# A layer of RWKV-style recurrence, differential attention and product-key expert lookup

A Trainium2 kernel in Tile, and a series of changes to it. Each change is traced through the code, then its result is given.

`body` takes 1024 tokens in two groups of 512. For each group `mix` computes the recurrent and attention branches and the output projection, and `pick` and `choose` select experts. The four blocks of the first group go through `peer`, which gathers expert rows with indirect DMA and sums them on the Vector engine. The last 512 tokens go through `gates`, which spreads their gate values over all experts, and `dense`, which runs over all experts with matmuls from operands split into high and low float32r parts. The eight PSUM banks are divided over the tags `zb`, `rb`, `ab` and `ob`. All semaphores and slot waits come from the traced reads and writes of tiles and scratch tensors, and scheduling happens when the whole kernel has been traced.

## The inputs

The reference program's inputs, by name, type and shape:

~~~text
x: float32 [1, 1024, 1024]
norm_mix_w: float32 [1, 1024]
w_in: float32 [1, 1024, 5376]
shift_mu: float32 [1, 1792]
w0: float32 [1, 512]
w2: float32 [1, 64, 512]
a0: float32 [1, 512]
a2: float32 [1, 64, 512]
g2: float32 [1, 128, 512]
k_k: float32 [1, 512]
k_a: float32 [1, 512]
r_k: float32 [1, 8, 64]
lnx_w: float32 [1, 512]
lnx_b: float32 [1, 512]
lam_q1: float32 [1, 64]
lam_k1: float32 [1, 64]
lam_q2: float32 [1, 64]
lam_k2: float32 [1, 64]
subln_w: float32 [1, 128]
proj_a: float32 [1, 512, 1024]
proj_b: float32 [1, 512, 1024]
w_out: float32 [1, 1024, 1024]
norm_ffn_w: float32 [1, 1024]
peer_wq: float32 [1, 1024, 2048]
peer_keys: float32 [1, 8, 2, 128, 128]
peer_u: float32 [1, 16384, 1024]
peer_v: float32 [1, 16384, 1024]
final_norm_w: float32 [1024]
~~~

## The kernel

This version passes the check below. Parts that the changes do not touch are left out, as marked.

~~~python
import math
from contextlib import ExitStack
import concourse.bass as bass
import concourse.tile as tile
from concourse import mybir
from concourse._compat import with_exitstack
F32 = mybir.dt.float32
F32R = mybir.dt.float32r
BF = mybir.dt.bfloat16
I32 = mybir.dt.int32
U32 = mybir.dt.uint32
AF = mybir.ActivationFunctionType
OP = mybir.AluOpType
AX = mybir.AxisListType
PSUM = bass.MemoryType.PSUM
P = 128
D = 1024
T = 1024
NEG = -3.0e38
CDEC = math.exp(-0.5)
CH = 64
GROUPS = [(0, 512), (512, 512)]
NR = 16
NR2 = 4
NA = 10
N4 = 4
NU = 5
ND = 4
NB = 5
NW = 3
NRAW = 4
NVR = 6
NZ = 1
NE = 16
NG = (2, 3, 3, 8)
MV = (0, 3)
CHO = (1, 1, 1, 1, 0)
CHB = CH * (CH + 1)
CE = 4
CV = 2
NV = (8, 6)
@with_exitstack
def body(ctx: ExitStack, tc: tile.TileContext, ins, out, dbg=None):
    nc = tc.nc
    dbg = dbg or {}
    kp = ctx.enter_context(tc.tile_pool(name="kp", bufs=1))
    wp = ctx.enter_context(tc.tile_pool(name="wp", bufs=2))
    pp_ = ctx.enter_context(tc.tile_pool(name="pp", bufs=1))
    hp = ctx.enter_context(tc.tile_pool(name="hp", bufs=1))
    ps = ctx.enter_context(tc.tile_pool(name="ps", bufs=1, space=PSUM))
    mix_pool = tc.tile_pool(name="gp", bufs=1)
    gp = mix_pool.__enter__()
    def zbank(name):
        return ps.tile([P, 512], F32, name=name, tag="zb", bufs=2)
    def rbank(name):
        return ps.tile([P, 512], F32, name=name, tag="rb", bufs=3)
    def abank(name):
        return ps.tile([P, 512], F32, name=name, tag="ab", bufs=2)
    def obank(name):
        return ps.tile([P, 512], F32, name=name, tag="ob", bufs=1)
    def rt(name, dt=F32):
        return gp.tile([P, 512], dt, name=name, tag="rt", bufs=NR)
    def r2(name):
        return gp.tile([P, D], F32, name=name, tag="r2", bufs=NR2)
    def at(name, dt=F32):
        return hp.tile([P, 512], dt, name=name, tag="at", bufs=NA)
    def ht(name, tag):
        return hp.tile([P, 8, 512], F32R, name=name, tag=tag, bufs=1)
    def t4(name):
        return hp.tile([P, D], F32, name=name, tag="t4", bufs=N4)
    def tiny(name, n, bufs=2, dt=F32):
        return hp.tile([P, n], dt, name=name, bufs=bufs)
    def v4(ap):
        return ap.rearrange("p (a s) -> p a s", s=P)
    def show(name, ap, idx=None):
        if name in dbg:
            d = dbg[name]
            nc.sync.dma_start(d if idx is None else d[idx], ap)
    def const(name, shape, dt=F32):
        t = kp.tile(shape, dt, name=name)
        nc.sync.dma_start(t, ins[name])
        return t
    ident = const("ident", [P, P])
    pp = const("pp", [P, 14 + 4 * 7 + 1])
    mu = pp[:, 0:14]
# ... lines 86 to 99 left out
    iota = kp.tile([P, 256], BF, name="iota_b")
    nc.vector.tensor_copy(iota, iota_f)
    om = kp.tile([P, 14], F32, name="om")
    nc.vector.tensor_scalar(om, mu, -1.0, 1.0, op0=OP.mult, op1=OP.add)
    oka = kp.tile([P, 4], F32, name="oka")
    nc.vector.tensor_scalar(oka, kaw, -1.0, 1.0, op0=OP.mult, op1=OP.add)
    sub8 = kp.tile([P, 1], F32, name="sub8")
    nc.vector.tensor_scalar(sub8, subw, 0.8, None, op0=OP.mult)
    ones = kp.tile([P, 2], F32, name="ones")
    nc.vector.memset(ones, 1.0)
    lprod = kp.tile([64, 2], F32, name="lprod")
    nc.vector.tensor_tensor(lprod, lam4[:, 0:2], lam4[:, 2:4], op=OP.mult)
    lps = abank("lps")
    nc.tensor.matmul(lps[:, 0:2], ones[0:64, 0:1].to_broadcast([64, P]), lprod, start=True, stop=True)
    lamc = kp.tile([P, 2], F32, name="lamc")
    lex = kp.tile([P, 2], F32, name="lex")
# ... lines 116 to 119 left out
    carry = kp.tile([P, 14], F32, name="carry")
# ... lines 121 to 126 left out
    def wsplit(src):
        raw = wp.tile([P, 512], F32, name="wraw", bufs=NRAW)
        nc.sync.dma_start(raw, src)
        hi = wp.tile([P, 512], F32R, name="whi", bufs=NW)
        lo = wp.tile([P, 512], F32R, name="wlo", bufs=NW)
        nc.scalar.activation(hi, raw, AF.Copy)
        nc.vector.tensor_tensor(lo, raw, hi.bitcast(F32), op=OP.subtract)
        return hi, lo
    def wmul(o, src, xh, xl, n=8, step=1):
        w = []
        for k0 in range(0, n, step):
            ks = range(k0, k0 + step)
            for k in ks:
                if k % 4 == 0:
                    w.append(wsplit(src[k // 4]))
                hi = w[-1][0][:, (k % 4) * P:(k % 4 + 1) * P]
                nc.tensor.matmul(o, hi, xh(k), start=(k == 0), stop=False)
# ... lines 144 to 147 left out
    def split(src, hi, lo):
        nc.scalar.activation(hi, src, AF.Copy)
        nc.vector.tensor_tensor(lo, src, hi.bitcast(F32), op=OP.subtract)
    def mm3(o, ah, al, bh, bl, first, last):
        nc.tensor.matmul(o, ah, bh, start=first, stop=False)
        nc.tensor.matmul(o, ah, bl, start=False, stop=False)
        nc.tensor.matmul(o, al, bh, start=False, stop=last)
    def invroot(ssq, n, scale, eps, op1=OP.add, pool=None):
        w = (pool or hp).tile([P, 32], F32, name="rsw", bufs=2)
        x, y, t, xh = (w[:, 8 * i:8 * i + n] for i in range(4))
        nc.vector.tensor_scalar(x, ssq, scale, eps, op0=OP.mult, op1=op1)
        nc.vector.tensor_scalar(xh, x, -0.5, None, op0=OP.mult)
        nc.vector.tensor_single_scalar(y.bitcast(U32), x.bitcast(U32), 1, op=OP.logical_shift_right)
        nc.vector.tensor_scalar(y.bitcast(U32), y.bitcast(U32), -1.0, 1597463007.0, op0=OP.mult, op1=OP.add)
        for _ in range(3):
            nc.vector.tensor_tensor(t, y, y, op=OP.mult)
            nc.vector.tensor_tensor(t, t, xh, op=OP.mult)
            nc.vector.scalar_tensor_tensor(y, t, 1.5, y, op0=OP.add, op1=OP.mult)
        return y
    HALVES = (slice(0, 512), slice(512, D))
    def norm_w(name):
        w = [rt("nw") for _ in HALVES]
        for t, c in zip(w, HALVES):
            nc.sync.dma_start(t, ins[name][:, c].to_broadcast([P, 512]))
        return w
    def normed(src, w):
        xn = [rt("xn") for _ in HALVES]
        ssq = tiny("ssq", 2)
        for i in range(2):
            nc.scalar.activation(xn[i], src[i], AF.Square, accum_out=ssq[:, i:i + 1])
        nc.vector.tensor_tensor(ssq[:, 0:1], ssq[:, 0:1], ssq[:, 1:2], op=OP.add)
        r = invroot(ssq[:, 0:1], 1, 1.0 / D, 1e-6)
        for i in range(2):
            nc.vector.scalar_tensor_tensor(xn[i], src[i], r[:, 0:1], w[i], op0=OP.mult, op1=OP.mult)
        return xn
    def to_cols(xn, a, hi, lo):
        o = slice(a * P, (a + 1) * P)
        for i in range(2):
            b = abank("tr")
            for k in range(4):
                nc.tensor.transpose(b[:, k * P:(k + 1) * P], xn[i][:, k * P:(k + 1) * P], ident)
            ks = slice(4 * i, 4 * i + 4)
            nc.scalar.activation(hi[:, ks, o], v4(b), AF.Copy)
            nc.vector.tensor_tensor(lo[:, ks, o], v4(b), hi[:, ks, o].bitcast(F32), op=OP.subtract)
    def head_stats(sq, W, scale, eps, op1):
        n = W // P
        b = rbank("hs")
        for a in range(n):
            nc.tensor.matmul(b[:, 2 * a:2 * a + 2], sq[:, a * P:(a + 1) * P], blk[:, 63:65], start=True, stop=True)
# ... lines 197 to 204 left out
    def mix(gi, t0, W):
        TT = W // P
        NC = W // CH
# ... lines 208 to 217 left out
        def zt(ct):
            b = zbank("z")[:, :W]
            wmul(b, ins["w_in"][ct], lambda k: hh_[:, k, :W], lambda k: hl_[:, k, :W])
            return b
        def shifted(ct, name, bufs):
            b = zt(ct)
            z = gp.tile([P, 512], F32, name=name, bufs=bufs)[:, :W]
            nc.scalar.activation(z, b, AF.Copy, scale=om[:, ct:ct + 1])
            m = mu[:, ct:ct + 1]
            nc.vector.scalar_tensor_tensor(z[:, 1:W], b[:, 0:W - 1], m, z[:, 1:W], op0=OP.mult, op1=OP.add)
            nc.vector.scalar_tensor_tensor(z[:, 0:1], carry[:, ct:ct + 1], m, z[:, 0:1], op0=OP.mult, op1=OP.add)
            nc.vector.tensor_copy(carry[:, ct:ct + 1], b[:, W - 1:W])
            return z
        c3 = lambda ap: ap.rearrange("p (c s) -> p c s", s=CH)
        c4 = lambda ap: ap.rearrange("p (a c s) -> p a c s", c=2, s=CH)
        def rkv(h):
            return shifted(4 + h, "kz", NZ), shifted(h, "rz", NZ), shifted(8 + h, "vz", NZ)
        def rwkv(h, kz, rz, vz):
# ... lines 236 to 243 left out
            L = rt_("L")
# ... lines 245 to 251 left out
            Ep = gp.tile([P, 8, CH + 1], F32, name="Ep", bufs=1)[:, :NC, :]
# ... lines 253 to 256 left out
            G = tiny("G", 8, 2)[:, :NC]
            nc.vector.tensor_copy(G[:, :, None], Ep[:, :, CH:CH + 1])
            KR = r2("KR").rearrange("p (k c s) -> p k c s", k=2, s=CH)[:, :, :NC, :]
# ... lines 260 to 274 left out
            HC = (slice(0, 64), slice(64, P))
            QN = 2 * TT
            MBK = []
# ... lines 278 to 288 left out
            MB, MK = MBK
            def totok(name, f):
                b = rbank("tt")[:, :W]
                for a in range(TT):
                    nc.tensor.transpose(b[:, a * P:(a + 1) * P], f(a), ident)
                t = rt_(name)
                nc.scalar.activation(t, b, AF.Copy)
                return v4(t)
# ... lines 297 to 306 left out
            ab = gp.tile([64, 16, 16], F32, name="ab16", bufs=1)
            z = gp.tile([64, 16, 16], F32, name="z16", bufs=1)
            pr = gp.tile([64, 64], F32, name="pr16", bufs=2)
# ... lines 310 to 326 left out
            XT = qv(rt("XT"))
# ... lines 328 to 332 left out
            def each(name, l, r):
                b = qv(rbank(name))
                for q in range(QN):
                    for rs in HC:
                        nc.tensor.matmul(b[rs, q, :], l[rs, q, :], r(rs, q), start=True, stop=True)
                return b
            at_q = lambda t: lambda rs, q: t[rs, q, :]
            X = qv(rt("X"))
            nc.scalar.activation(X, each("xtr", XT, lambda rs, q: eyec[rs, :]), AF.Copy)
            for l in range(2):
                M = qv(rt("M"))
                nc.vector.tensor_tensor(M, MB[:, :, 0:CH], lvl[:, l:l + 1, :].to_broadcast([P, QN, CH]), op=OP.mult)
                Y = qv(rt("Y"))
# ... lines 346 to 349 left out
            def bytok(name, l, src, scale):
                b = rbank(name)[:, :W]
                for a in range(TT):
                    for hh in range(2):
                        for rs in HC:
                            nc.tensor.matmul(v4(b)[rs, a, HC[hh]], l[rs, hh * TT + a, 0:CH], src[rs, a, HC[hh]],
                                             start=True, stop=True)
                t = rt_(name)
                nc.scalar.activation(t, b, AF.Copy, scale=scale)
                return v4(t)
# ... lines 360 to 362 left out
            def byfeat(names, *terms):
                bs = [rbank(names) for _ in HC]
                o = [b[:, 0:TT * CH].rearrange("p (a s) -> p a s", s=CH) for b in bs]
                for a in range(TT):
                    for i, (l, r) in enumerate(terms):
                        for hh in range(2):
                            for par, rs in enumerate(HC):
                                nc.tensor.matmul(o[par][HC[hh], a, :], l[rs, a, HC[hh]], r(rs, a, hh),
                                                 start=(i == 0), stop=(i == len(terms) - 1))
                return o
# ... lines 373 to 390 left out
            S = states[h]
            for c in range(NC):
# ... lines 393 to 399 left out
                Sn = kp.tile([P, CH], F32, name=f"st{h}", tag=f"st{h}", bufs=2)
# ... lines 401 to 408 left out
                S = Sn
# ... lines 410 to 422 left out
        def att_in(h):
# ... lines 424 to 438 left out
            if t0 + W < T:
                nc.sync.dma_start(ins["k_s"][h, :, t0:t0 + W], kT)
                nc.sync.dma_start(ins["v_s"][h, :, t0:t0 + W], vn)
            return qT, kT, vn
        def attention(h, qT, kT, vn, fill):
            slope = 2.0 ** (-2 * (h + 1))
            segs = []
            if t0:
                ko, vo = at("ko")[:, :t0], at("vo")[:, :t0]
                nc.sync.dma_start(ko, ins["k_s"][h, :, 0:t0])
                nc.sync.dma_start(vo, ins["v_s"][h, :, 0:t0])
                segs.append((0, t0, ko, vo))
            segs.append((t0, t0 + W, kT, vn))
            bo = obank("oT")[:, :W]
            def scores(a):
                n = t0 + (a + 1) * P
                mx, pr = tiny("mx", 6), [t4("sc") for _ in range(2)]
                for j, (k0, k1, kk_, _) in enumerate(segs):
                    k1 = min(k1, n)
                    o0 = 896 - (n - P) + k0
                    bs = [abank("sc")[:, :k1 - k0] for _ in range(2)]
                    for c, b in enumerate(bs):
                        rs = slice(64 * c, 64 * c + 64)
                        nc.tensor.matmul(b, qT[rs, a * P:(a + 1) * P], kk_[rs, 0:k1 - k0], start=True, stop=True)
                    for c, b in enumerate(bs):
                        nc.vector.tensor_tensor_reduce(
                            out=pr[c][:, k0:k1], in0=b, in1=dist[:, o0:o0 + k1 - k0],
                            scale=slope, scalar=NEG if j == 0 else mx[:, c:c + 1],
                            op0=OP.add, op1=OP.max, accum_out=mx[:, 4 * j + c:4 * j + c + 1])
                return mx, pr
            def values(a, mx, pr):
                n = t0 + (a + 1) * P
                sm = tiny("sm", 2)
                m0 = 4 * (len(segs) - 1)
                nc.vector.tensor_scalar(mx[:, 2:4], mx[:, m0:m0 + 2], -1.0, None, op0=OP.mult)
                for c in range(2):
                    nc.scalar.activation(pr[c][:, :n], pr[c][:, :n], AF.Exp, bias=mx[:, 2 + c:3 + c],
                                         accum_out=sm[:, c:c + 1])
                nc.vector.reciprocal(sm, sm)
                nc.vector.tensor_tensor(sm, sm, lamc, op=OP.mult)
                if t0:
                    dg = at("dg")
                    for c in range(2):
                        nc.scalar.activation(dg[:, c * P:(c + 1) * P], ident, AF.Copy, scale=sm[:, c:c + 1])
                else:
                    nc.vector.tensor_scalar(pr[0][:, :n], pr[0][:, :n], sm[:, 0:1], None, op0=OP.mult)
                    nc.vector.scalar_tensor_tensor(pr[0][:, :n], pr[1][:, :n], sm[:, 1:2], pr[0][:, :n],
                                                   op0=OP.mult, op1=OP.add)
                for k0, k1, _, vv in segs:
                    k1 = min(k1, n)
                    b = abank("pT")[:, :k1 - k0]
                    for k in range(k0, k1, P):
                        o = b[:, k - k0:k - k0 + P]
                        if t0:
                            for c in range(2):
                                nc.tensor.matmul(o, pr[c][:, k:k + P], dg[:, c * P:(c + 1) * P],
                                                 start=(c == 0), stop=(c == 1))
                        else:
                            nc.tensor.transpose(o, pr[0][:, k:k + P], ident)
                    pT = at("pT")[:, :k1 - k0]
                    nc.scalar.activation(pT, b, AF.Copy)
                    for k in range(k0, k1, P):
                        s = slice(k - k0, k - k0 + P)
                        nc.tensor.matmul(bo[:, a * P:(a + 1) * P], vv[:, s], pT[:, s],
                                         start=(k == 0), stop=(k == n - P))
            nxt = scores(0)
            for a in range(TT):
                now, nxt = nxt, scores(a + 1) if a + 1 < TT else None
                fill()
                values(a, *now)
            oT = at("oT")[:, :W]
            nc.scalar.activation(oT, bo, AF.Copy)
            sq = at("sq")[:, :W]
            nc.scalar.activation(sq, oT, AF.Square)
            b = abank("hs")
            for a in range(TT):
                nc.tensor.matmul(b[:, 2 * a:2 * a + 2], sq[:, a * P:(a + 1) * P], ones, start=True, stop=True)
            r = invroot(b[:, 0:2 * TT:2], TT, 1.0 / 128, 1e-5)
            b = abank("hb")[:, :W]
            for a in range(TT):
                nc.tensor.transpose(b[:, a * P:(a + 1) * P], r[:, a:a + 1].to_broadcast([P, P]), ident)
            nc.vector.scalar_tensor_tensor(oT, oT, sub8, b, op0=OP.mult, op1=OP.mult)
            show("yab", oT, (4 + h, slice(None), slice(t0, t0 + W)))
            nc.sync.dma_start(ins["y_s"][gi, 4 + h, :, :W], oT)
        def gate_in(i):
            b = zt(26 + i)
            s = gp.tile([P, 512], F32, name="sgo", bufs=1)[:, :W]
            nc.scalar.activation(s, b, AF.Sigmoid)
            nc.sync.dma_start(ins["g_s"][gi, i, :, :W], s)
# ... lines 528 to 530 left out
        nc.scalar.activation(gl, gl, AF.Sigmoid)
        show("lora", lo_, (slice(None), slice(t0, t0 + W)))
        zz, q = rkv(0), att_in(0)
        yield
# ... lines 535 to 537 left out
            def fill():
                if left[0]:
                    left[0] -= 1
                    gate_in(next(order))
# ... lines 542 to 558 left out
        for d in range(8):
            m = []
            for i in range(2):
                sgm = at("sgm")[:, :W]
                nc.sync.dma_start(sgm, ins["g_s"][gi, 8 * i + d, :, :W])
                b = zbank("pj")[:, :W]
                wmul(b, ins["proj"][d, i:i + 1], lambda k: yh[4 * i + k], lambda k: yl[4 * i + k], 4)
                t = mg[d // 2][:, d % 2 * 512:d % 2 * 512 + W] if i == 0 else sgm
                nc.vector.tensor_tensor(t, sgm, b, op=OP.mult)
                m.append(t)
            nc.vector.tensor_tensor(m[0], m[0], m[1], op=OP.add)
            show("mrg", m[0], (d, slice(None), slice(t0, t0 + W)))
            mcat.append(m[0])
        mh, ml = [], []
        for m in mcat:
            mh.append(rt_("mh", F32R))
            ml.append(rt_("ml", F32R))
            split(m, mh[-1], ml[-1])
        fh, fl = ht("fh", "hh"), ht("fl", "hl")
        x1, nw = [], norm_w("nfw")
        for a in range(TT):
            x1.append(t4("x1"))
            nc.sync.dma_start(x1[a], ins["x"][t0 + a * P:t0 + (a + 1) * P, :])
        banks = [f("xo") for f in (zbank, zbank, rbank, rbank, rbank, abank, abank, obank)[:2 * TT]]
        for k in range(8):
            w = [wsplit(ins["w_out"][k, i]) for i in range(2)]
            for a in range(TT):
                o = slice(a * P, (a + 1) * P)
                for i in range(2):
                    mm3(banks[2 * a + i], mh[k][:, o], ml[k][:, o], *w[i], k == 0, k == 7)
        for a in range(TT):
            rows = slice(t0 + a * P, t0 + (a + 1) * P)
            xs = [x1[a][:, c] for c in HALVES]
            for i in range(2):
                nc.vector.tensor_tensor(xs[i], xs[i], banks[2 * a + i], op=OP.add)
            nc.sync.dma_start(ins["x1s"][rows, :], x1[a])
            show("x1", x1[a], t0 // P + a)
            hn = normed(xs, nw)
            if t0 + a * P < T - ND * P:
                for i, c in enumerate(HALVES):
                    nc.sync.dma_start(ins["hfs"][rows, c], hn[i])
            to_cols(hn, a, fh, fl)
        yield fh, fl
    def pick(t0, W, fh, fl):
        TT = W // P
        vi = [at("vi") for _ in range(TT)]
        v1 = [t[:, 0:256].rearrange("p (h c j) -> p h c j", h=8, c=2) for t in vi]
        i1 = [t[:, 256:512].bitcast(U32).rearrange("p (h c j) -> p h c j", h=8, c=2) for t in vi]
        for hc in range(16):
            h, c = hc // 2, hc % 2
            kt_ = wp.tile([P, P], F32, name="keyt", bufs=2)
            nc.sync.dma_start(kt_, ins["keysT"][hc])
            b = zbank("q")[:, :W]
            wmul(b, ins["wq"][hc], lambda k: fh[:, k, :W], lambda k: fl[:, k, :W])
            q = at("pq")[:, :W]
            nc.scalar.activation(q, b, AF.Copy)
            b = abank("s")[:, :W]
            for a in range(TT):
                nc.tensor.matmul(b[:, a * P:(a + 1) * P], q[:, a * P:(a + 1) * P], kt_, start=True, stop=True)
            s = at("psc")[:, :W]
            nc.scalar.activation(s, b, AF.Copy)
            for a in range(TT):
                sa = s[:, a * P:(a + 1) * P]
# ... lines 622 to 629 left out
    REG = [(0, 2, 16, 0), (2, 2, 8, 32), (4, 4, 4, 48), (8, 8, 2, 64)]
    NCAND = 80
    def choose(v1, i1, bi, last):
# ... lines 633 to 649 left out
        gate = pp_.tile([P, P], F32, name="gate", bufs=NB)
        g3 = gate.rearrange("p (h j) -> p h j", h=8)
        nc.vector.tensor_tensor(g3, vals, vals[:, :, 0:1].to_broadcast([P, 8, 16]), op=OP.subtract)
        nc.scalar.activation(gate, gate, AF.Exp)
        gsum = tiny("gsum", 8)
        nc.vector.tensor_reduce(gsum, g3, op=OP.add, axis=AX.X)
        nc.vector.reciprocal(gsum, gsum)
        nc.vector.tensor_tensor(g3, g3, gsum[:, :, None].to_broadcast([P, 8, 16]), op=OP.mult)
        d1, d2 = at("d1"), at("d2")
        pf, g1, h2, q = (d1[:, k * P:(k + 1) * P] for k in range(4))
        sh, ir = (d2[:, k * P:(k + 1) * P].bitcast(U32) for k in range(2))
        fi, fj = (d2[:, k * P:(k + 1) * P] for k in range(2, 4))
        nc.vector.tensor_copy(pf, cif)
        nc.vector.tensor_scalar(g1, pf, 32.0, None, op0=OP.is_ge)
        nc.vector.scalar_tensor_tensor(h2, pf, 48.0, g1, op0=OP.is_ge, op1=OP.add)
        nc.vector.scalar_tensor_tensor(q, pf, 64.0, h2, op0=OP.is_ge, op1=OP.add)
        nc.vector.tensor_scalar(sh, q, -1.0, 4.0, op0=OP.mult, op1=OP.add)
        nc.vector.tensor_tensor(ir, cif, sh, op=OP.logical_shift_right)
        nc.vector.tensor_copy(fi, ir)
        nc.vector.tensor_tensor(ir, ir, sh, op=OP.logical_shift_left)
        nc.vector.tensor_tensor(fj, pf, ir, op=OP.subtract)
        nc.vector.scalar_tensor_tensor(g1, h2, 2.5, g1, op0=OP.mult, op1=OP.add)
        nc.vector.scalar_tensor_tensor(g1, q, -4.0, g1, op0=OP.mult, op1=OP.add)
# ... lines 673 to 678 left out
        for c in range(2):
            oh = t4("oh").bitcast(BF).rearrange("p (h i s) -> p h i s", h=8, i=16)
            te = t4("te").bitcast(BF).rearrange("p (h i s) -> p h i s", h=8, i=16)
            nc.scalar.activation(te, tb[:, :, c, :][:, :, :, None].to_broadcast([P, 8, 16, 16]), AF.Copy)
            nc.vector.tensor_tensor(oh, ij[:, c * P:(c + 1) * P].rearrange("p (h s) -> p h s", h=8)[:, :, None, :]
                                    .to_broadcast([P, 8, 16, 16]),
                                    iota.rearrange("p (i s) -> p i s", i=16)[:, None].to_broadcast([P, 8, 16, 16]),
                                    op=OP.is_equal)
            nc.vector.tensor_tensor(oh, oh, te, op=OP.mult)
            for w in (8, 4, 2):
                nc.vector.tensor_tensor(oh[:, :, 0:w, :], oh[:, :, 0:w, :], oh[:, :, w:2 * w, :], op=OP.add)
            ec = ch[:, (4 + c) * P:(5 + c) * P]
            nc.vector.tensor_tensor(ec.rearrange("p (h s) -> p h s", h=8), oh[:, :, 0, :], oh[:, :, 1, :], op=OP.add)
            e.append(ec)
        if last:
            b = abank("sl")
            for k, src in enumerate((*e, gate)):
                nc.tensor.transpose(b[:, k * P:(k + 1) * P], src, ident)
            sl = at("sl")
            nc.scalar.activation(sl[:, 0:3 * P], b[:, 0:3 * P], AF.Copy)
            if "ids" not in dbg:
                return sl
        ids = pp_.tile([P, P], I32, name="ids", bufs=NB)
        nc.vector.scalar_tensor_tensor(ids, e[0], 128.0, e[1], op0=OP.mult, op1=OP.add)
        show("ids", ids, bi)
        show("gate", gate, bi)
        return sl if last else (ids, gate)
    def gather(src, ids, j):
        t = pp_.tile([P, D], F32, name="uv", bufs=NU)
        nc.gpsimd.indirect_dma_start(out=t, out_offset=None, in_=ins[src],
                                     in_offset=bass.IndirectOffsetOnAxis(ap=ids[:, j:j + 1], axis=0))
        return t
    def finish(acc, rows, pool, tag, bufs):
        ssq = pool.tile([P, 1], F32, name="ssqf", bufs=2)
        fnw = pool.tile([P, D], F32, name="fnw", tag=tag, bufs=bufs)
        nc.scalar.activation(fnw, acc, AF.Square, accum_out=ssq)
        nc.sync.dma_start(fnw, ins["fnw"].to_broadcast([P, D]))
        r = invroot(ssq, 1, 1.0 / D, 1e-6, pool=pool)
        nc.vector.scalar_tensor_tensor(acc, acc, r[:, 0:1], fnw, op0=OP.mult, op1=OP.mult)
        nc.sync.dma_start(out[rows, :], acc)
    def peer(bi, ids, gate):
        rows = slice(bi * P, (bi + 1) * P)
        act = pp_.tile([P, P], F32, name="act", bufs=2)
        hb = pp_.tile([P, D], F32, name="hb", tag="ha", bufs=2)
        nc.sync.dma_start(hb, ins["hfs"][rows, :])
        for j in range(P):
            u = gather("u", ids, j)
            nc.vector.scalar_tensor_tensor(u, u, 1.0, hb, op0=OP.mult, op1=OP.mult, accum_out=act[:, j:j + 1])
        nc.scalar.activation(act, act, AF.Gelu)
        nc.vector.tensor_tensor(act, act, gate, op=OP.mult)
        acc = pp_.tile([P, D], F32, name="acc", tag="ha", bufs=2)
        nc.sync.dma_start(acc, ins["x1s"][rows, :])
        for j in range(P):
            v = gather("v", ids, j)
            nc.vector.scalar_tensor_tensor(acc, v, act[:, j:j + 1], acc, op0=OP.mult, op1=OP.add)
        finish(acc, rows, pp_, "uv", NU)
    def gates(sp, a, sl, eye8):
        e1, g = sl[:, 0:P], sl[:, 2 * P:3 * P]
        e2 = sl[:, 3 * P:].bitcast(BF)[:, 0:P]
        nc.scalar.activation(e2, sl[:, P:2 * P], AF.Copy)
        for q in range(0, P, 32):
            st = sp.tile([P, P // CE, 32, CE], F32, name="st", bufs=2)
            for t in range(0, 32, 4):
                o1 = sp.tile([P, 4, P], F32, name="oh", bufs=4)
                nc.vector.tensor_tensor(o1, eye_row[:, None, :].to_broadcast([P, 4, P]),
                                        e1[:, q + t:q + t + 4, None].to_broadcast([P, 4, P]), op=OP.is_equal)
                if t % 8 == 0:
                    o2 = sp.tile([P, P, 8], BF, name="ohb", bufs=2)
                    nc.vector.tensor_tensor(o2, eye8, e2[:, None, q + t:q + t + 8].to_broadcast([P, P, 8]),
                                            op=OP.is_equal)
                b = abank("gb")
                o3 = sp.tile([P, 4, P], F32, name="ohg", bufs=2)
                for k in range(4):
                    nc.scalar.activation(o3[:, k], o2[:, :, t % 8 + k], AF.Copy, scale=g[:, q + t + k:q + t + k + 1])
                    nc.tensor.matmul(b[:, k * P:(k + 1) * P], o3[:, k], o1[:, k], start=True, stop=True)
                nc.scalar.activation(st[:, :, t:t + 4, :].rearrange("p c t f -> p t c f"),
                                     b.rearrange("p (t c f) -> p t c f", t=4, f=CE), AF.Copy)
            s0 = a * P + q
            nc.sync.dma_start(ins["gd_s"][:, :, s0:s0 + 32, :].rearrange("c p t f -> p c t f"), st)
    def dots(e, W, fh, fl):
        b = zbank("ua")[:, :W]
        wmul(b, ins["ut"][e], lambda k: fh[:, k, :W], lambda k: fl[:, k, :W], step=8)
        return b
    def ahead(sp, W, fh, fl, es):
        for e in es:
            t = sp.tile([P, 512], F32, name="ue", bufs=2)[:, :W]
            nc.scalar.activation(t, dots(e, W, fh, fl), AF.Copy)
            nc.sync.dma_start(ins["a_s"][e, :, 0:W], t)
    def dense(t0, W, fh, fl):
        TT = W // P
        fp = ctx.enter_context(tc.tile_pool(name="fp", bufs=1))
        acc = []
        for a in range(TT):
            acc.append(t4("accd"))
            nc.sync.dma_start(acc[a], ins["x1s"][t0 + a * P:t0 + (a + 1) * P, :])
        outs = [(a, 0) for a in range(TT)] + [(a, 1) for a in range(TT)][::-1]
        banks = (rbank, rbank, rbank, obank, abank, abank)
        kept = {o: f("yk") for o, f in zip(outs, banks)}
        moved = outs[len(banks):]
        gt = [None]
        def head(e):
            if e % CE == 0:
                gt[0] = fp.tile([P, 512, CE], F32, name="gt", bufs=2)
                nc.sync.dma_start(gt[0][:, :W], ins["gd_s"][e // CE, :, 0:W, :])
            w = fp.tile([P, 512], F32, name="gw", bufs=2)[:, :W]
            if e < NE:
                nc.sync.dma_start(w, ins["a_s"][e, :, 0:W])
            nc.scalar.activation(w, w if e < NE else dots(e, W, fh, fl), AF.Gelu)
            nc.vector.tensor_tensor(w, w, gt[0][:, :W, e % CE], op=OP.mult)
            v = []
            ah, al = at("ah", F32R)[:, :W], at("al", F32R)[:, :W]
            split(w, ah, al)
            for h, c in enumerate(HALVES):
                raw = fp.tile([P, 512], F32, name="vraw", bufs=NVR)
                nc.sync.dma_start(raw, ins["v"][e * P:(e + 1) * P, c])
                v.append([fp.tile([P, 512], F32R, name=n, tag=f"v{h}", bufs=NV[h]) for n in ("vh", "vl")])
                split(raw, *v[h])
            return ah, al, v
        def add(o, b, r, first, last):
            ts = slice(o[0] * P, (o[0] + 1) * P)
            mm3(b, r[0][:, ts], r[1][:, ts], *r[2][o[1]], first, last)
        def rest(o, rs):
            b = zbank("yr")
            for i, r in enumerate(rs):
                add(o, b, r, i == 0, i == CV - 1)
            y = acc[o[0]][:, HALVES[1]]
            nc.vector.tensor_tensor(y, y, b, op=OP.add)
        rs = [head(0)]
        for e in range(P):
            nxt = head(e + 1) if e + 1 < P else None
            full = rs[:CV] if e % CV == 0 and e else None
            if full:
                rs = rs[CV:]
            for n, (o, b) in enumerate(kept.items()):
                if full and n in MV:
                    rest(moved[MV.index(n)], full)
                add(o, b, rs[-1], e == 0, e == P - 1)
            rs.append(nxt)
        for o in moved:
            rest(o, rs[:CV])
        for a in range(TT):
            for h in range(2):
                if (a, h) in kept:
                    y = acc[a][:, HALVES[h]]
                    nc.vector.tensor_tensor(y, y, kept[a, h], op=OP.add)
            finish(acc[a], slice(t0 + a * P, t0 + (a + 1) * P), fp, "gt", 2)
    todo, late = [], []
    for gi, (t0, W) in enumerate(GROUPS):
        m = mix(gi, t0, W)
        for n in CHO:
            next(m)
            todo += [(c[2], *choose(*c)) for c in late[:n]]
            late = late[n:]
        fh, fl = next(m)
        last = gi == len(GROUPS) - 1
        if last:
            mix_pool.__exit__(None, None, None)
        late = pick(t0, W, fh, fl)
    if "nopeer" not in dbg:
        with tc.tile_pool(name="sp", bufs=1) as sp:
            eye_f = sp.tile([P, P * 8], F32, name="eye_f", bufs=1)
            nc.sync.dma_start(eye_f, ins["eye8"])
            eye8 = sp.tile([P, P, 8], BF, name="eye8", bufs=1)
            nc.vector.tensor_copy(eye8.rearrange("p e t -> p (e t)"), eye_f)
            o = W - ND * P
            fh, fl = fh[:, :, o:W], fl[:, :, o:W]
            for a, c in enumerate(late[o // P:]):
                gates(sp, a, choose(*c), eye8)
                ahead(sp, ND * P, fh, fl, range(a * NE // ND, (a + 1) * NE // ND))
            todo += [(c[2], *choose(*c)) for c in late[:o // P]]
        dense(t0 + o, ND * P, fh, fl)
        for t in todo:
            peer(*t)
def prepare(inputs):
    import numpy as np
    g = {k: np.asarray(v) for k, v in inputs.items()}
    c = np.ascontiguousarray
    f = np.float32
    a = {}
    a["x"] = c(g["x"].reshape(T, D))
    wt = lambda w: c(w.reshape(2, 4, P, -1, P).transpose(3, 0, 2, 1, 4).reshape(-1, 2, P, 512))
    a["w_in"] = wt(g["w_in"][0])
    a["proj"] = wt(np.concatenate([g["proj_a"][0], g["proj_b"][0]], axis=0))
    a["w_out"] = c(g["w_out"][0].reshape(8, P, 2, 512).transpose(0, 2, 1, 3))
    a["wq"] = wt(g["peer_wq"][0])
    a["keysT"] = c(g["peer_keys"][0].reshape(16, P, P).transpose(0, 2, 1))
    a["u"], a["v"] = c(g["peer_u"][0]), c(g["peer_v"][0])
    a["ut"] = c(a["u"].reshape(P, P, 2, 4, P).transpose(0, 2, 4, 3, 1).reshape(P, 2, P, 512))
    a["nmw"] = c(g["norm_mix_w"][0].reshape(1, D))
    a["nfw"] = c(g["norm_ffn_w"][0].reshape(1, D))
    a["fnw"] = c(g["final_norm_w"].reshape(1, D))
    col = lambda v, n: v.reshape(n, P).T
    a["pp"] = c(np.concatenate(
        [col(g["shift_mu"][0], 14)]
        + [col(g[n][0].reshape(-1), 4) for n in ("w0", "a0", "k_k", "k_a", "r_k", "lnx_w", "lnx_b")]
        + [g["subln_w"][0].reshape(P, 1)], axis=1))
    a["lam4"] = c(np.stack([g["lam_q1"][0], g["lam_q2"][0], g["lam_k1"][0], g["lam_k2"][0]], axis=1))
    a["lora"] = c(np.stack([np.concatenate([g["w2"][0], g["a2"][0]], axis=0), g["g2"][0]], axis=1))
    a["ident"] = np.eye(P, dtype=f)
    s = np.arange(P)[:, None] % CH
    t = np.arange(CH)[None, :]
    a["mask2"] = c(np.concatenate([t > s, t >= s], axis=1).astype(f))
    lv = []
    for b in (16, 32):
        lv.append(((s // (2 * b)) == (t // (2 * b))) & ((t // b) % 2 == 1) & ((s // b) % 2 == 0))
    a["lvl"] = c(np.stack(lv, axis=1).astype(f))
    a["eyec"] = (s == t).astype(f)
    p = np.arange(P)
    same = (p[:, None] // CH) == (p[None, :] // CH)
    a["eye16"] = c(np.tile(np.eye(16, dtype=f)[None], (64, 1, 1)))
    a["blk"] = same.astype(f)
    rm = np.ones((P, 512), f)
    rm[:, ::CH] = 0
    a["rmask"] = rm
    dq = np.arange(P)[:, None] - (np.arange(T)[None, :] - 896)
    a["dist"] = np.where(dq >= 0, -dq, NEG).astype(f)
    a["eye_row"] = c(np.tile(np.arange(P, dtype=f)[None], (P, 1)))
    a["eye8"] = c(np.tile(np.repeat(np.arange(P, dtype=f), 8)[None], (P, 1)))
    a["iota"] = c(np.tile(np.repeat(np.arange(16, dtype=f), 16)[None], (P, 1)))
    return a
SCRATCH = {"x1s": (T, D), "hfs": (T, D), "k_s": (4, P, T), "v_s": (4, P, T),
           "y_s": (4, 8, P, 512), "g_s": (4, 16, P, 512),
           "gd_s": (P // CE, P, 512, CE), "a_s": (NE, P, 512),
           "m_s": (2, 2, 8 * CHB), "z_s": (2, 2, 8 * CHB)}
def kernel(**inputs):
    import numpy as np
    import concourse.bacc as bacc
    from concourse.bass_utils import run_bass_kernel_spmd
    arrays = prepare(inputs)
    nc = bacc.Bacc("TRN2", target_bir_lowering=False, num_devices=1)
    ins = {k: nc.dram_tensor(k, v.shape, mybir.dt.from_np(v.dtype), kind="ExternalInput").ap()
           for k, v in arrays.items()}
    for k, s in SCRATCH.items():
        ins[k] = nc.dram_tensor(k, s, F32, kind="Internal").ap()
    out = nc.dram_tensor("out_0_dram", (T, D), F32, kind="ExternalOutput").ap()
    with tile.TileContext(nc) as tc:
        body(tc, ins, out)
    r = run_bass_kernel_spmd(nc, [arrays], core_ids=[0])
    return np.asarray(r.results[0]["out_0_dram"]).reshape(1, T, D)
~~~

## The check

Each version is built for the chip and then run in the instruction-level simulator with its race detector on. The run must end, and the outputs must be finite and agree with the reference within bounds. A version can fail by a data race (a PSUM bank conflict among them), a semaphore race, a deadlock, NaN or inf, wrong values, a read of memory that it has not written, or a refusal by the build. The simulator fills memory that was never written with NaN and refuses most reads of bytes that still belong to an earlier tile. Tile gives a tile its slot at its first write; tiles of one tag take their slots in the order in which the code first writes them, while other ready work may be reordered; a deadlock over slots is found when the kernel is built.

## Change 1, to the kernel above

This one passes the check and is taken as given; a later change starts from it.

~~~diff
--- before.py
+++ after.py
@@ -26,7 +26,8 @@
 N4 = 4
 NU = 5
 ND = 4
-NB = 5
+NB = 4
+VP = (0,)
 NW = 3
 NRAW = 4
 NVR = 6
@@ -53,7 +54,9 @@
     def zbank(name):
         return ps.tile([P, 512], F32, name=name, tag="zb", bufs=2)
     def rbank(name):
-        return ps.tile([P, 512], F32, name=name, tag="rb", bufs=3)
+        return ps.tile([P, 512], F32, name=name, tag="rb", bufs=2)
+    def vbank(name):
+        return ps.tile([P, 512], F32, name=name, tag="vb", bufs=1)
     def abank(name):
         return ps.tile([P, 512], F32, name=name, tag="ab", bufs=2)
     def obank(name):
@@ -579,18 +582,19 @@
         for a in range(TT):
             x1.append(t4("x1"))
             nc.sync.dma_start(x1[a], ins["x"][t0 + a * P:t0 + (a + 1) * P, :])
-        banks = [f("xo") for f in (zbank, zbank, rbank, rbank, rbank, abank, abank, obank)[:2 * TT]]
-        for k in range(8):
-            w = [wsplit(ins["w_out"][k, i]) for i in range(2)]
+        for i, fs in enumerate(((zbank, zbank, rbank, rbank), (abank, abank, obank, zbank))):
+            banks = [f("xo") for f in fs[:TT]]
+            for k in range(8):
+                w = wsplit(ins["w_out"][k, i])
+                for a in range(TT):
+                    o = slice(a * P, (a + 1) * P)
+                    mm3(banks[a], mh[k][:, o], ml[k][:, o], *w, k == 0, k == 7)
             for a in range(TT):
-                o = slice(a * P, (a + 1) * P)
-                for i in range(2):
-                    mm3(banks[2 * a + i], mh[k][:, o], ml[k][:, o], *w[i], k == 0, k == 7)
+                xs = x1[a][:, HALVES[i]]
+                nc.vector.tensor_tensor(xs, xs, banks[a], op=OP.add)
         for a in range(TT):
             rows = slice(t0 + a * P, t0 + (a + 1) * P)
             xs = [x1[a][:, c] for c in HALVES]
-            for i in range(2):
-                nc.vector.tensor_tensor(xs[i], xs[i], banks[2 * a + i], op=OP.add)
             nc.sync.dma_start(ins["x1s"][rows, :], x1[a])
             show("x1", x1[a], t0 // P + a)
             hn = normed(xs, nw)
@@ -702,7 +706,16 @@
         nc.vector.scalar_tensor_tensor(ids, e[0], 128.0, e[1], op0=OP.mult, op1=OP.add)
         show("ids", ids, bi)
         show("gate", gate, bi)
-        return sl if last else (ids, gate)
+        if last:
+            return sl
+        if bi not in VP:
+            return ids, gate, None
+        nc.vector.scalar_tensor_tensor(pf, e[0], 128.0, e[1], op0=OP.mult, op1=OP.add)
+        b = abank("idT")[:, 0:P]
+        nc.tensor.transpose(b, pf, ident)
+        idsT = pp_.tile([P, P], I32, name="idsT", bufs=2)
+        nc.vector.tensor_copy(idsT, b)
+        return ids, gate, idsT
     def gather(src, ids, j):
         t = pp_.tile([P, D], F32, name="uv", bufs=NU)
         nc.gpsimd.indirect_dma_start(out=t, out_offset=None, in_=ins[src],
@@ -716,7 +729,7 @@
         r = invroot(ssq, 1, 1.0 / D, 1e-6, pool=pool)
         nc.vector.scalar_tensor_tensor(acc, acc, r[:, 0:1], fnw, op0=OP.mult, op1=OP.mult)
         nc.sync.dma_start(out[rows, :], acc)
-    def peer(bi, ids, gate):
+    def peer(bi, ids, gate, idsT):
         rows = slice(bi * P, (bi + 1) * P)
         act = pp_.tile([P, P], F32, name="act", bufs=2)
         hb = pp_.tile([P, D], F32, name="hb", tag="ha", bufs=2)
@@ -772,7 +785,7 @@
             acc.append(t4("accd"))
             nc.sync.dma_start(acc[a], ins["x1s"][t0 + a * P:t0 + (a + 1) * P, :])
         outs = [(a, 0) for a in range(TT)] + [(a, 1) for a in range(TT)][::-1]
-        banks = (rbank, rbank, rbank, obank, abank, abank)
+        banks = (rbank, rbank, vbank, obank, abank, abank)
         kept = {o: f("yk") for o, f in zip(outs, banks)}
         moved = outs[len(banks):]
         gt = [None]
@@ -846,8 +859,10 @@
                 gates(sp, a, choose(*c), eye8)
                 ahead(sp, ND * P, fh, fl, range(a * NE // ND, (a + 1) * NE // ND))
             todo += [(c[2], *choose(*c)) for c in late[:o // P]]
+        for t in todo[:len(VP)]:
+            peer(*t)
         dense(t0 + o, ND * P, fh, fl)
-        for t in todo:
+        for t in todo[len(VP):]:
             peer(*t)
 def prepare(inputs):
     import numpy as np
@@ -896,7 +911,7 @@
     a["eye8"] = c(np.tile(np.repeat(np.arange(P, dtype=f), 8)[None], (P, 1)))
     a["iota"] = c(np.tile(np.repeat(np.arange(16, dtype=f), 16)[None], (P, 1)))
     return a
-SCRATCH = {"x1s": (T, D), "hfs": (T, D), "k_s": (4, P, T), "v_s": (4, P, T),
+SCRATCH = {"x1s": (T, D), "yv_s": (2, P, D), "hfs": (T, D), "k_s": (4, P, T), "v_s": (4, P, T),
            "y_s": (4, 8, P, 512), "g_s": (4, 16, P, 512),
            "gd_s": (P // CE, P, 512, CE), "a_s": (NE, P, 512),
            "m_s": (2, 2, 8 * CHB), "z_s": (2, 2, 8 * CHB)}
~~~

## Change 2, on top of change 1

~~~diff
--- before.py
+++ after.py
@@ -739,12 +739,46 @@
             nc.vector.scalar_tensor_tensor(u, u, 1.0, hb, op0=OP.mult, op1=OP.mult, accum_out=act[:, j:j + 1])
         nc.scalar.activation(act, act, AF.Gelu)
         nc.vector.tensor_tensor(act, act, gate, op=OP.mult)
-        acc = pp_.tile([P, D], F32, name="acc", tag="ha", bufs=2)
-        nc.sync.dma_start(acc, ins["x1s"][rows, :])
-        for j in range(P):
-            v = gather("v", ids, j)
-            nc.vector.scalar_tensor_tensor(acc, v, act[:, j:j + 1], acc, op0=OP.mult, op1=OP.add)
+        if idsT is None:
+            acc = pp_.tile([P, D], F32, name="acc", tag="ha", bufs=2)
+            nc.sync.dma_start(acc, ins["x1s"][rows, :])
+            for j in range(P):
+                v = gather("v", ids, j)
+                nc.vector.scalar_tensor_tensor(acc, v, act[:, j:j + 1], acc, op0=OP.mult, op1=OP.add)
+        else:
+            with tc.high_priority():
+                values(bi, act, idsT)
+            acc = pp_.tile([P, D], F32, name="acc", tag="ha", bufs=2)
+            nc.sync.dma_start(acc, ins["x1s"][rows, :])
+            y = pp_.tile([P, D], F32, name="uv", bufs=NU)
+            nc.sync.dma_start(y, ins["yv_s"][bi % 2])
+            nc.vector.tensor_tensor(acc, acc, y, op=OP.add)
         finish(acc, rows, pp_, "uv", NU)
+    def values(bi, act, idsT):
+        b = vbank("aT")[:, 0:P]
+        nc.tensor.transpose(b, act, ident)
+        actT = pp_.tile([P, P], F32, name="actT", bufs=1)
+        nc.scalar.activation(actT, b, AF.Copy)
+        wa = pp_.tile([P, D], F32, name="wa", tag="ha", bufs=2)
+        nc.gpsimd.memset(wa, 0.0)
+        for c in range(0, P, 32):
+            nc.scalar.activation(wa[:, 0:D:32], actT[:, c:c + 32], AF.Copy)
+            if c % 64 == 0:
+                b = vbank("yv")
+            o = slice(c % 64 * 8, c % 64 * 8 + 256)
+            for i in range(32):
+                v = gather("v", idsT, c + i)
+                for k in range(4):
+                    nc.tensor.matmul(b[32 * k:32 * k + 32, o], wa[:, 31 * i:31 * i + 32], v[:, 256 * k:256 * k + 256],
+                                     start=(i == 0), stop=(i == 31))
+            if c % 64:
+                t = pp_.tile([P, D], F32, name="uv", bufs=NU)
+                nc.scalar.activation(t[:, 0:512], b, AF.Copy)
+                for n in range(2):
+                    t0 = c - 32 + 32 * n
+                    for k in range(4):
+                        nc.sync.dma_start(ins["yv_s"][bi % 2, t0:t0 + 32, 256 * k:256 * k + 256],
+                                          t[32 * k:32 * k + 32, 256 * n:256 * n + 256])
     def gates(sp, a, sl, eye8):
         e1, g = sl[:, 0:P], sl[:, 2 * P:3 * P]
         e2 = sl[:, 3 * P:].bitcast(BF)[:, 0:P]
~~~

For blocks with an `idsT`, the change replaces the Vector accumulation over `v` rows by a new `values` function that uses matmuls into `vbank` and stores through `yv_s`. Two things are to be checked: whether slots of `uv`, `ha` and `vb` come free in an order that lets `values` finish under `high_priority`, and whether each `wa` window adds only token `c + i`'s sum to `b`.

`ha` has two slots, for `hb` and `wa`; `acc` takes `hb`'s, free after the 128th `u` product. `vb` has one: `aT` frees it at the copy into `actT`, and the first `yv` at the copy into `t`. `t` takes a `uv` slot that an earlier `v` freed by its four matmuls into the current `b`, and `t` frees it after eight stores. `y`, `fnw` and the `yk` bank of `dense` come later. Every wait points to earlier work, and priority only chooses among ready work, so `values` ends.

Column `32*j` of `wa` holds token `c + j`, all else zero. A window starts at `31*i`, so that column sits at `32*j - 31*i`: `i` for `j = i`, but `i - 32` and `i + 32` for its neighbours, outside 0 to 31. Only row `i` receives the sum. The second 32 tokens start again in the same bank, after the rewrite of `wa` that waits for the matmuls of the first 32; the Trainium skill's PSUM page says this clears written bits, not data, so finished columns 0 to 255 stay. The `n` stores send the two column halves to `c - 32` and `c`.

Verdict: it passes the check.

Result: the version passed the check.

## Change 3, to the kernel above

~~~diff
--- before.py
+++ after.py
@@ -53,7 +53,9 @@
     def zbank(name):
         return ps.tile([P, 512], F32, name=name, tag="zb", bufs=2)
     def rbank(name):
-        return ps.tile([P, 512], F32, name=name, tag="rb", bufs=3)
+        return ps.tile([P, 512], F32, name=name, tag="rb", bufs=2)
+    def vbank(name):
+        return ps.tile([P, 512], F32, name=name, tag="vb", bufs=1)
     def abank(name):
         return ps.tile([P, 512], F32, name=name, tag="ab", bufs=2)
     def obank(name):
~~~

The change lowers `bufs` of the `rb` tag from 3 to 2 and defines a one-slot `vbank` that nothing calls. Two things are to be checked: whether the `xo` banks accumulated across the `k` loop can all obtain slots while `whi` and `wlo` rotate, and whether the `rbank` tiles in `kept` can all obtain slots while `dense` accumulates over `e`.

`banks` names eight tiles at `TT` 4, and `banks[2]`, `banks[3]` and `banks[4]` are the three `rbank` ones. They are read only by `nc.vector.tensor_tensor(xs[i], xs[i], banks[2 * a + i], op=OP.add)`, after the `k` loop. The first two hold both `rb` slots until those adds, which follow their `k == 7` matmuls, so `banks[4]` cannot take its `k == 0` matmul.

`banks[4]` is `a` 2, `i` 0, and reads `w[0]` of every `k`. The `whi` tiles of `w[0]` for `k` 0, 1 and 2 therefore stay held, and `NW` is 3. The `w[1]` tiles of `k` 0 and 1 go free, because `banks[1]`, `banks[3]`, `banks[5]` and `banks[7]` have slots. `w[1]` of `k` 2 then finds no `whi` slot. `banks[3]` stops after `k` 1 and `banks[2]` after `k` 2; neither reaches `k` 7, and the circle closes.

`kept` in `dense` has the same shortage over `e`, three `rbank` tiles on two slots. `dense` reads `fh` and `fl`, which are built from the projection's banks, so the projection is met first.

Verdict: it deadlocks.

Result: the version deadlocked.

~~~text
DeadlockException: Deadlock detected!
Tile keyt_5845 (needed by I-5846, InstDMACopy from kernel.py::612) is waiting for a slot of tag 'keyt' (without tag= or offset=, a tile's tag is its name) of pool 'wp' (bufs=2); all of that tag's slots are held by keyt_5701, keyt_5773.
Tile Ep_8709 (needed by I-8710, InstMemset from kernel.py::255) is waiting for a slot of tag 'Ep' (without tag= or offset=, a tile's tag is its name) of pool 'gp' (bufs=1); all of that tag's slots are held by Ep_7492.
Tile z16_8805 (needed by I-8813, InstTensorCopy from kernel.py::321) is waiting for a slot of tag 'z16' (without tag= or offset=, a tile's tag is its name) of pool 'gp' (bufs=1); all of that tag's slots are held by z16_7588.
[cut]
~~~

## Change 4, on top of change 2

~~~diff
--- before.py
+++ after.py
@@ -819,7 +819,7 @@
             acc.append(t4("accd"))
             nc.sync.dma_start(acc[a], ins["x1s"][t0 + a * P:t0 + (a + 1) * P, :])
         outs = [(a, 0) for a in range(TT)] + [(a, 1) for a in range(TT)][::-1]
-        banks = (rbank, rbank, vbank, obank, abank, abank)
+        banks = (rbank, rbank, rbank, obank, abank, abank)
         kept = {o: f("yk") for o, f in zip(outs, banks)}
         moved = outs[len(banks):]
         gt = [None]
~~~

The change makes the third bank of `kept` in `dense` an `rbank` tile where it was a `vbank` tile. Two things are to be checked: whether every `rbank` tile in `kept` can hold an `rb` slot from its first matmul to its final read, and whether the six `kept` outputs and the two in `moved` still use separate banks while they accumulate.

`kept` gives `rbank` to `(0, 0)`, `(1, 0)` and `(2, 0)`, and tag `rb` has `bufs=2`. `add` writes each tile for `e` from 0 to 127, and `nc.vector.tensor_tensor(y, y, kept[a, h], op=OP.add)` reads it only after that loop. The first two tiles take both slots at `e` 0. The `(2, 0)` tile must wait for a read that follows their matmuls at `e` 127.

Each `head` takes `vh` and `vl` of tag `v0`, and `NV[0]` is 8, which is four heads. `(2, 0)` reads these tiles of every head through `*r[2][o[1]]`, and its matmul for head 0 is stuck, so heads 0 to 3 keep all eight. Head 4's `vh` gets no slot. `(0, 0)` and `(1, 0)` stop after `e` 3, never reach `e` 127 and never give up `rb`. The circle closes.

The other outputs sit in `ob` and `ab`, and `rest` accumulates `moved` in `zb`. These tags have slots of their own, so no two accumulating outputs share a bank; the third `rbank` tile is not aliased but left without one.

Verdict: it deadlocks.

Result: the version deadlocked.

~~~text
DeadlockException: Deadlock detected!
Tile whi_19792 (needed by I-19794, InstActivation from kernel.py::135) is waiting for a slot of tag 'whi' (without tag= or offset=, a tile's tag is its name) of pool 'wp' (bufs=3); all of that tag's slots are held by whi_19704, whi_19718, whi_19778.
Tile wraw_19954 (needed by I-19955, InstDMACopy from kernel.py::132) is waiting for a slot of tag 'wraw' (without tag= or offset=, a tile's tag is its name) of pool 'wp' (bufs=4); all of that tag's slots are held by wraw_19790, wraw_19866, wraw_19880, wraw_19940.
Tile yk_18984 (needed by I-19036, InstMatmult from kernel.py::155) is waiting for a slot of tag 'rb' of pool 'ps' (bufs=2); all of that tag's slots are held by yk_18982, yk_18983.
[cut]
~~~

## Change 5, to the kernel above

~~~diff
--- before.py
+++ after.py
@@ -26,7 +26,8 @@
 N4 = 4
 NU = 5
 ND = 4
-NB = 5
+NB = 4
+VP = (0,)
 NW = 3
 NRAW = 4
 NVR = 6
@@ -702,7 +703,16 @@
         nc.vector.scalar_tensor_tensor(ids, e[0], 128.0, e[1], op0=OP.mult, op1=OP.add)
         show("ids", ids, bi)
         show("gate", gate, bi)
-        return sl if last else (ids, gate)
+        if last:
+            return sl
+        if bi not in VP:
+            return ids, gate, None
+        nc.vector.scalar_tensor_tensor(pf, e[0], 128.0, e[1], op0=OP.mult, op1=OP.add)
+        b = abank("idT")[:, 0:P]
+        nc.tensor.transpose(b, pf, ident)
+        idsT = pp_.tile([P, P], I32, name="idsT", bufs=2)
+        nc.vector.tensor_copy(idsT, b)
+        return ids, gate, idsT
     def gather(src, ids, j):
         t = pp_.tile([P, D], F32, name="uv", bufs=NU)
         nc.gpsimd.indirect_dma_start(out=t, out_offset=None, in_=ins[src],
@@ -716,7 +726,7 @@
         r = invroot(ssq, 1, 1.0 / D, 1e-6, pool=pool)
         nc.vector.scalar_tensor_tensor(acc, acc, r[:, 0:1], fnw, op0=OP.mult, op1=OP.mult)
         nc.sync.dma_start(out[rows, :], acc)
-    def peer(bi, ids, gate):
+    def peer(bi, ids, gate, idsT):
         rows = slice(bi * P, (bi + 1) * P)
         act = pp_.tile([P, P], F32, name="act", bufs=2)
         hb = pp_.tile([P, D], F32, name="hb", tag="ha", bufs=2)
@@ -846,8 +856,10 @@
                 gates(sp, a, choose(*c), eye8)
                 ahead(sp, ND * P, fh, fl, range(a * NE // ND, (a + 1) * NE // ND))
             todo += [(c[2], *choose(*c)) for c in late[:o // P]]
+        for t in todo[:len(VP)]:
+            peer(*t)
         dense(t0 + o, ND * P, fh, fl)
-        for t in todo:
+        for t in todo[len(VP):]:
             peer(*t)
 def prepare(inputs):
     import numpy as np
@@ -896,7 +908,7 @@
     a["eye8"] = c(np.tile(np.repeat(np.arange(P, dtype=f), 8)[None], (P, 1)))
     a["iota"] = c(np.tile(np.repeat(np.arange(16, dtype=f), 16)[None], (P, 1)))
     return a
-SCRATCH = {"x1s": (T, D), "hfs": (T, D), "k_s": (4, P, T), "v_s": (4, P, T),
+SCRATCH = {"x1s": (T, D), "yv_s": (2, P, D), "hfs": (T, D), "k_s": (4, P, T), "v_s": (4, P, T),
            "y_s": (4, 8, P, 512), "g_s": (4, 16, P, 512),
            "gd_s": (P // CE, P, 512, CE), "a_s": (NE, P, 512),
            "m_s": (2, 2, 8 * CHB), "z_s": (2, 2, 8 * CHB)}
~~~

The change cuts `NB` to 4, has `choose` build a transposed `idsT` for block 0, passes it to `peer`, and runs the first `peer` call before `dense`. Two things are to be checked: whether the `gate` tiles of the last group can get slots from readers that do not wait on them, and whether `pf` may be overwritten and transposed where `choose` now does so.

The four `choose` calls for the first group leave four `gate` tiles in `todo`, which fill `NB` = 4. The last group's first `gate` needs one released, and block 0's last reader is `nc.vector.tensor_tensor(act, act, gate, op=OP.mult)` in `peer`. That read needs `ids`, `hb` from `hfs` rows stored by the first group, `act` and 128 `uv` gathers; `hb`, `act` and the gathers lie in tags of `pp_` that only `peer` and its callees write. None of these waits on a later `gate`, so the release comes although the call stands after the `gates` loop. The last group's tiles are read by the transposes into `sl` and pass the one slot along.

`pf` is `d1[:, 0:P]`; its last printed reader before the new write is `nc.vector.tensor_tensor(fj, pf, ir, op=OP.subtract)`, and the write waits for every read traced before it. Its inputs `e[0]` and `e[1]` are slices of `ch`, a tile other than `d1`, so they do not overlap. The ids end at 127*128 + 127 = 16383, exact in fp32 and `I32`. `tensor_copy` into `idsT` frees the `abank` tile.

Verdict: it passes the check.

Result: the version passed the check.
